# A change to a kernel

A Trainium2 kernel in raw Bass. Each change is traced through the code before it is run; then its result is given, and at the end why.

## The inputs

From the reference program:

~~~python
D_MODEL = 1024
BATCH = 1
SEQ = 1024
DEPTH = 1
DEC_BATCH = 1
DEC_SEQ = 32
PAST_LEN = 1024
CHUNK = 64
N_META = 16
HEAD_DIM = 64
FOX_HEADS = 8
SB_HEADS = 8
FOX_WIDTH = FOX_HEADS * HEAD_DIM
SB_WIDTH = SB_HEADS * HEAD_DIM
Q_BLOCK = 128
NORM_EPS = 1e-6
MASK_VALUE = -1e30
PEER_HEADS = 8
PEER_N_KEYS = 128
PEER_N_EXPERTS = PEER_N_KEYS * PEER_N_KEYS
PEER_DK = 256
PEER_HALF = PEER_DK // 2
PEER_TOPK = 16
PEER_BLOCK = 256
IN_SIZES = (FOX_WIDTH, FOX_WIDTH, FOX_WIDTH, FOX_HEADS, SB_WIDTH, SB_WIDTH, SB_WIDTH, D_MODEL, D_MODEL)
IN_WIDTH = sum(IN_SIZES)
SPLIT_POINTS = tuple(int(s) for s in np.cumsum(IN_SIZES)[:-1])
kernel_name = "gated_fox_stickbreak_peer_stream_step"
_drawn_inputs = setup_inputs
def setup_inputs(seed: int = 0) -> dict:
    key = jax.random.key(seed)
    ks = jax.random.split(key, 24)
    nrm = lambda k, shape, s=1.0: jax.random.normal(k, shape, jnp.float32) * s
    cache_len = N_META + PAST_LEN
    return {
        "x_prompt": nrm(ks[0], (BATCH, SEQ, D_MODEL)),
        "x_sample": nrm(ks[1], (DEC_BATCH, DEC_SEQ, D_MODEL)),
        "cache_fox_k": nrm(ks[2], (DEPTH, DEC_BATCH, cache_len, FOX_HEADS, HEAD_DIM)),
        "cache_fox_v": nrm(ks[3], (DEPTH, DEC_BATCH, cache_len, FOX_HEADS, HEAD_DIM)),
        "cache_fox_logf": jax.nn.log_sigmoid(2.0 + nrm(ks[4], (DEPTH, DEC_BATCH, cache_len, FOX_HEADS), 0.5)),
        "cache_sb_k": nrm(ks[5], (DEPTH, DEC_BATCH, cache_len, SB_HEADS, HEAD_DIM)),
        "cache_sb_v": nrm(ks[6], (DEPTH, DEC_BATCH, cache_len, SB_HEADS, HEAD_DIM)),
        "meta_tokens": nrm(ks[7], (N_META, D_MODEL)),
        "norm_mix": 1.0 + nrm(ks[8], (DEPTH, D_MODEL), 0.02),
        "w_in": nrm(ks[9], (DEPTH, D_MODEL, IN_WIDTH), D_MODEL ** -0.5),
        "b_forget": 2.0 + nrm(ks[10], (DEPTH, FOX_HEADS), 0.1),
        "fox_q_norm": 1.0 + nrm(ks[11], (DEPTH, HEAD_DIM), 0.02),
        "fox_k_norm": 1.0 + nrm(ks[12], (DEPTH, HEAD_DIM), 0.02),
        "w_o_fox": nrm(ks[13], (DEPTH, FOX_WIDTH, D_MODEL), FOX_WIDTH ** -0.5),
        "w_o_sb": nrm(ks[14], (DEPTH, SB_WIDTH, D_MODEL), SB_WIDTH ** -0.5),
        "w_out": nrm(ks[15], (DEPTH, D_MODEL, D_MODEL), D_MODEL ** -0.5),
        "norm_ffn": 1.0 + nrm(ks[16], (DEPTH, D_MODEL), 0.02),
        "w_peer_q": nrm(ks[17], (DEPTH, D_MODEL, PEER_HEADS * PEER_DK), D_MODEL ** -0.5),
        "peer_sub_keys_1": nrm(ks[18], (DEPTH, PEER_N_KEYS, PEER_HALF), PEER_HALF ** -0.5),
        "peer_sub_keys_2": nrm(ks[19], (DEPTH, PEER_N_KEYS, PEER_HALF), PEER_HALF ** -0.5),
        "expert_u": nrm(ks[20], (DEPTH, PEER_N_EXPERTS, D_MODEL), D_MODEL ** -0.5),
        "expert_v": nrm(ks[21], (DEPTH, PEER_N_EXPERTS, D_MODEL), PEER_HEADS ** -0.5),
    }
def setup_inputs(seed=0):
    import zlib
    import numpy as np
    out = dict(_drawn_inputs(seed))
    spreads = {}
    factors = {'cache_fox_logf': 74.27,
     'norm_mix': 2.693,
     'fox_q_norm': 5.33,
     'fox_k_norm': 3.129,
     'norm_ffn': 4.852}
    for name, (base, spread) in spreads.items():
        noise = np.random.default_rng([zlib.crc32(name.encode()), seed]).standard_normal(out[name].shape)
        drawn = base * np.exp(spread * noise) if base else spread * noise
        out[name] = __import__('jax').numpy.asarray(drawn.astype(out[name].dtype))
    for name, factor in factors.items():
        out[name] = (out[name] * factor).astype(out[name].dtype)
    return out
~~~

## The kernel

This version passes the check below. Parts that the changes do not touch are left out, as marked.

~~~python
from contextlib import ExitStack
import concourse.bass as bass
from concourse import mybir
F32 = mybir.dt.float32
F32R = mybir.dt.float32r
BF16 = mybir.dt.bfloat16
U32 = mybir.dt.uint32
ALU = mybir.AluOpType
ACT = mybir.ActivationFunctionType
AX = mybir.AxisListType
P = 128
D = 1024
KD = D // P
HEADS = 8
DH = 64
WID = HEADS * DH
META = 16
NP = META + 1024
NS = 32
PAST = META + 1024
KS = PAST + NS
T = NP + NS
TILES = -(-T // P)
LAST = T - (TILES - 1) * P
EPS = 1e-6
MASK = -1e30
KINDS = 2
BANK = 512
START = 1
NK = 128
TOPK = 16
PAIRS = HEADS // 2
PW = 2 * DH
LOT = 4
NU = 9
ND = 4
LOTS = NK // LOT
WAVES = (((0,),), ((1, 2),), ((3, 4),), ((5, 6),), ((7,), (8,)))
CHUNKS = 16
NW = 3
CW = 4 * BANK
def rows_of(t):
    return P if t < TILES - 1 else LAST
def query_rows(t):
    return P if t < TILES - 1 else NS
def row_parts(t):
    if t < TILES - 1:
        return [(0, 0, P, META + t * P)]
    return [(1, 0, NS, 0), (0, NS, META, 0)]
def positions(t):
    if t < TILES - 1:
        return [(0, P, META + t * P)]
    return [(0, NS, NP), (NS, META, 0)]
def store_rows(eng, dests, src, t, sem):
    parts = row_parts(t)
    for which, r0, n, at in parts:
        eng.dma_start(dests[which][at:at + n, :], src[r0:r0 + n, :]).then_inc(sem, 16)
    return 16 * len(parts)
class Chain:
    def __init__(self, eng, sem, base=0):
        self.eng, self.sem, self.base, self.n = eng, sem, base, 0
    def __call__(self, ins):
        self.n += 1
        ins.then_inc(self.sem, 1)
        self.eng.wait_ge(self.sem, self.base + self.n)
def project(nc, io, dram, keep, consts):
    cq = keep["cq"]
    ident = consts["ident"]
    CH = 10
    NST, NPS = 4, 4
    with ExitStack() as ctx:
        sb = lambda n, s, d=F32: ctx.enter_context(nc.sbuf_tensor(n, s, d))
        sem = lambda n: ctx.enter_context(nc.semaphore(n))
# ... lines 74 to 94 left out
        ps = [ctx.enter_context(nc.psum_tensor(f"ps{i}", [P, BANK], F32)) for i in range(NPS)]
        pt = [ctx.enter_context(nc.psum_tensor(f"pt{i}", [P, BANK], F32)) for i in range(2)]
        pf = ctx.enter_context(nc.psum_tensor("pf", [P, BANK], F32))
        pc = ctx.enter_context(nc.psum_tensor("pc", [P, BANK], F32))
# ... lines 99 to 130 left out
        QK = (0, 1, 3, 4)
# ... lines 132 to 146 left out
        with nc.Block() as block:
# ... lines 148 to 169 left out
            def _(pe):
                def forget():
                    pe.wait_ge(small_in, 96)
                    for t in range(TILES):
                        for k in range(KD):
                            mm = nc.tensor.matmul(pf[0:rows_of(t), t * HEADS:(t + 1) * HEADS],
                                                  xg[:, k, t * P:t * P + rows_of(t)], wff[:, k, :],
                                                  start=k == 0, stop=k == KD - 1)
                    mm.then_inc(ff_ready, 1)
                def turn(c, t):
                    n, r = turn_no[c, t], rows_of(t)
                    if c in (0, 1):
                        pe.wait_ge(normed, norm_no[c, t] + 1)
                    else:
                        pe.wait_ge(staged, tiles.index((c, t)) + 1)
                    if n >= 2:
                        pe.wait_ge(turned_out, n - 1)
                    slot = tiles.index((c, t)) % NST
                    for g in range(4):
                        mm = nc.tensor.transpose(pt[n % 2][:, g * P:g * P + r],
                                                 stage[0:r, slot, g * P:(g + 1) * P], ident[0:r, 0:r])
                    mm.then_inc(turned, 1)
                pe.wait_ge(xg_ready, KD)
                forget()
                for n, (c, t) in enumerate(tiles):
# ... lines 195 to 201 left out
                    mm.then_inc(proj_ready, 1)
                    if n and tiles[n - 1] in turn_no:
                        turn(*tiles[n - 1])
                pe.wait_ge(logf_ready, 1)
# ... lines 206 to 219 left out
            def _(act):
# ... lines 221 to 228 left out
                def root(c, t):
                    act.wait_ge(hms, norm_no[c, t] + 1)
                    nc.scalar.activation(hs[0:rows_of(t), 1, :], hs[0:rows_of(t), 0, :], ACT.Sqrt).then_inc(hrt, 1)
                def turn_out(c, t):
                    n, r = turn_no[c, t], rows_of(t)
                    act.wait_ge(turned, n + 1)
                    if n >= 2:
                        act.wait_ge(t_stored[n % 2], turn_stored[n - 2])
                    src = pt[n % 2][:].rearrange("p (g t) -> p g t", g=4)[:, :, 0:r]
                    dst = tst[:, n % 2, :].rearrange("p (g t) -> p g t", g=4)[:, :, 0:r]
                    nc.scalar.activation(dst, src, ACT.Copy, scale=DH ** -0.5 if c in (0, 3) else 1.0).then_inc(turned_out, 1)
                act.wait_ge(rstd_ready, 1)
                for n, (c, t) in enumerate(tiles):
# ... lines 242 to 250 left out
                    nc.scalar.activation(dst, ps[n % NPS][0:r, :], ACT.Sigmoid if c >= 6 else ACT.Copy,
                                         scale=rstd[0:r, t:t + 1]).then_inc(staged, 1)
                    if n and tiles[n - 1] in norm_no:
                        root(*tiles[n - 1])
                    if n >= 2 and tiles[n - 2] in turn_no:
                        turn_out(*tiles[n - 2])
                act.wait_ge(ffz_ready, 1)
# ... lines 258 to 322 left out
            def _(pool):
                def store_turned(c, t):
                    n, r = turn_no[c, t], rows_of(t)
                    pool.wait_ge(turned_out, n + 1)
                    for r0, w, at in positions(t):
                        pool.dma_start(scratch[c][:, at:at + w].rearrange("(g p) t -> p g t", p=P),
                                       tst[:, n % 2, :].rearrange("p (g t) -> p g t", g=4)[:, :, r0:r0 + w]).then_inc(t_stored[n % 2], 16)
                vs = 0
                for n, (c, t) in enumerate(tiles):
# ... lines 332 to 343 left out
                    if c >= 6:
                        pool.dma_start(dram["gates"][t * P:t * P + r, (c - 6) * BANK:(c - 5) * BANK],
                                       stage[0:r, n % NST, :]).then_inc(s_stored[n % NST], 16)
                    if n >= 2 and tiles[n - 2] in turn_no:
                        store_turned(*tiles[n - 2])
                pool.wait_ge(logf_ready, 1)
# ... lines 350 to 361 left out
def keys_of(t):
    return META + (t + 1) * P if t < TILES - 1 else KS
def key_blocks(t):
    if t < TILES - 1:
        return [(j, META + j * P, P) for j in range(t + 1)] + [(8, 0, META)]
    return [(j, META + j * P, P) for j in range(8)] + [(8, 0, META), (9, PAST, NS)]
def turn_groups(t):
    blocks = key_blocks(t)
    return [blocks[i:i + 4] for i in range(0, len(blocks), 4)]
class Plan:
    def __init__(self):
        self.units, self.pairs, self.cks = [], [], []
# ... lines 374 to 405 left out
        self.pair_last = [last(1, i) for i in range(len(self.pairs))]
        self.ck_last = [max(n for n, u in enumerate(self.units) if u[2] == i and u[-1] == 0) for i in range(len(self.cks))]
        self.pair_loaded, total = [], [0, 0]
        for i, (g, sub, hp) in enumerate(self.pairs):
            total[i % 2] += 16 * (12 if sub[0] == TILES - 1 else 8)
            self.pair_loaded.append(total[i % 2])
        self.tiles = [sum(subs, ()) for subs in WAVES]
        self.lots = {}
        for g in range(1, len(WAVES)):
            steps = [("attend", g, s) for s in range(self.end[g] - self.first[g])]
            steps += [("merge", g, s) for s in range(len(merge_steps(self.tiles[g])))]
            first, count = self.tiles[g - 1][0] * LOTS, len(self.tiles[g - 1]) * LOTS
            for i, step in enumerate(steps):
                self.lots[step] = range(first + i * count // len(steps), first + (i + 1) * count // len(steps))
        self.rest = range(self.tiles[-1][0] * LOTS, ALL_SLOTS // LOT)
    def on_dve(self, k):
        j = k % NK
        return j % LOT == 0 or (j % LOT == 1 and j // LOT % 2 == 1)
def merge_steps(tiles):
    steps = [("outputs",), ("y", 0), ("y", 1), ("merged",), ("h", 0), ("h", 1), ("norm",), ("turned",)]
    picks = [(hp, ti) for hp in range(PAIRS) for ti in range(len(tiles))]
    for h in range(HEADS):
        ready = [x for x in picks[:1] if x[0] < h // 2]
        steps.append(("queries", h, ready[0] if ready else None))
        picks = picks[len(ready):]
    steps += [("halves", x) for x in picks]
    return steps + [("experts", ti, part) for ti in range(len(tiles)) for part in range(EXPERT_PARTS)]
EXPERT_PARTS = 5
ALL_SLOTS = (TILES - 1) * NK + NK // 4
def tile_of(k):
    return min(k // NK, TILES - 1)
def slots_to(t):
    return (t + 1) * NK if t < TILES - 1 else ALL_SLOTS
def stream(nc, io, dram, keep, consts):
    plan = Plan()
# ... lines 441 to 445 left out
    with ExitStack() as ctx:
        sb = lambda n, s, d=F32: ctx.enter_context(nc.sbuf_tensor(n, s, d))
        sem = lambda n: ctx.enter_context(nc.semaphore(n))
# ... lines 449 to 452 left out
        diag = [sb(f"diag{i}", [P, P]) for i in range(ND)]
        rows_u = sb("rows_u", [P, 4, NK], U32)
        gw = sb("gw", [P, 4, NK])
        dots = [sb(f"dots{i}", [P, LOT]) for i in range(2)]
        gel = [sb(f"gel{i}", [P, LOT]) for i in range(2)]
        wgt = [sb(f"wgt{i}", [P, LOT]) for i in range(2)]
        skt = sb("skt", [P, 2, NK])
        o = [[sb(f"o{k}{i}", [P, WID]) for i in range(2)] for k in range(KINDS)]
        rows_pk = sb("rows_pk", [P, NK // 4], U32)
        gw_pk = sb("gw_pk", [P, NK // 4])
        sel = sb("sel", [P, NS])
        stat = sb("stat", [P, 2, 4])
# ... lines 465 to 494 left out
        qh = [carve(2, 2 * P) for _ in range(2)]
        rest = [carve(4, NK) for _ in range(2)]
        top = [carve(2, HEADS, TOPK) for _ in range(2)]
        idx = [carve(2, HEADS, TOPK).bitcast(U32) for _ in range(2)]
# ... lines 499 to 501 left out
        picked_e = carve(2, HEADS, TOPK)
        rows_f = carve(NK)
        sm = carve(2, HEADS)
        n2t = ot
# ... lines 506 to 508 left out
        pv = ctx.enter_context(nc.psum_tensor("pv", [P, D], F32))
        pb = ctx.enter_context(nc.psum_tensor("pb", [P, 6, BANK], F32))
# ... lines 511 to 548 left out
        def normed_row(t):
            return nr[t % 3] if t < TILES - 1 else nr[TILES % 3]
        def slot_index(k):
            t, j = tile_of(k), k - tile_of(k) * NK
            return rows_u[:, t % 4, j:j + 1] if t < TILES - 1 else rows_pk[:, j:j + 1]
        def lot_gates(b):
            t, j = tile_of(b * LOT), b * LOT - tile_of(b * LOT) * NK
            return gw[:, t % 4, j:j + LOT] if t < TILES - 1 else gw_pk[:, j:j + LOT]
        def wave_heads(g):
            return g * HEADS
        def banks_before(g):
            return PAIRS * plan.tiles[g][0]
# ... lines 561 to 570 left out
        with nc.Block() as block:
# ... lines 572 to 597 left out
                def load_ck(i):
                    g, sub, h = plan.cks[i]
                    if i >= 3:
                        sp.wait_ge(minimum, plan.kind_no[plan.ck_last[i - 3]] + 1)
                    w, r = keys_of(sub[-1]), query_rows(sub[0])
                    src = dram["c_p"] if sub[0] < TILES - 1 else dram["c_s"]
                    sp.dma_start(ck[i % 3][0:r, 0:w], src[h:h + 1, 0:w].to_broadcast([r, w])).then_inc(ck_in[i % 3], 16)
                def load_chunk(g, c):
                    n = g * CHUNKS + c
                    if n >= NW:
                        wait_chunk_used(sp, *divmod(n - NW, CHUNKS))
                    sp.dma_start(wring[n % NW], io["w_stream"][c]).then_inc(chunk_in[n % NW], 16)
# ... lines 610 to 647 left out
            def _(pool):
# ... lines 649 to 658 left out
                def store_tile(t):
                    r = query_rows(t)
                    pool.wait_ge(ended, t + 1)
                    dst = io["y_p"][t * P:(t + 1) * P, :] if t < TILES - 1 else io["y_s"]
                    pool.dma_start(dst, hb[0:r]).then_inc(y_stored, 16)
                def load_tile(t):
                    r = query_rows(t)
                    pool.wait_ge(h_stored, 16 * (plan.tiles[[t in x for x in plan.tiles].index(True)][-1] + 1))
                    if t:
                        pool.wait_ge(y_stored, 16 * t)
                    pool.dma_start(hb[0:r], dram["h"][t * P:t * P + r, :]).then_inc(h_in, 16)
                for k in range(slots):
                    t, j = tile_of(k), k - tile_of(k) * NK
                    if j == 0:
                        if t < TILES - 1:
# ... lines 674 to 676 left out
                    gather(k)
                    if j == 5 * LOT and t:
                        store_tile(t - 1)
                    if j == (12 if t < TILES - 1 else 7) * LOT:
                        load_tile(t)
                store_tile(TILES - 1)
                pool.wait_ge(y_stored, 16 * TILES)
            @block.tensor
            def _(pe):
                def scores(n):
                    g, pair, cki, hp, hh, t, ti, tj, k = plan.units[n]
                    r, w = query_rows(t), keys_of(t)
                    diag_at = w - r
                    half = slice(hh * DH, (hh + 1) * DH)
                    pe.wait_ge(pair_in[pair % 2], plan.pair_loaded[pair])
                    for m, c0, c1 in plan.pieces[n]:
                        if m >= 3:
                            kind, count = plan.taken[m - 3]
                            pe.wait_ge(piece_taken[kind], count)
                        masked = c1 > diag_at
                        mm = nc.tensor.matmul(pb[0:r, m % 3, 0:c1 - c0], qt[k][pair % 2][half, tj * P:tj * P + r],
                                              kt[k][pair % 2][half, c0:c1], start=True, stop=not masked)
                        if masked:
                            m0 = max(diag_at, c0)
                            mm = nc.tensor.matmul(pb[0:r, m % 3, m0 - c0:c1 - c0], ident_b[:, 0:r],
                                                  masks[:, k, m0 - diag_at:c1 - diag_at], start=False, stop=True)
                        mm.then_inc(scored, 1)
                def turn(n, group):
                    g, pair, cki, hp, hh, t, ti, tj, k = plan.units[n]
                    r = query_rows(t)
                    i, blocks = plan.turns[n][group]
                    if group == 0:
                        pe.wait_ge(probs, n + 1)
                    if i >= 2:
                        pe.wait_ge(turned_out, i - 1)
                    for j, (slot, c0, w) in enumerate(blocks):
                        mm = nc.tensor.transpose(pb[0:w, 3 + i % 2, j * P:j * P + r], prob[k][plan.kind_no[n] % 2][0:r, c0:c0 + w],
                                                 ident[0:r, 0:r])
                    mm.then_inc(turned, 1)
                def values(n):
                    g, pair, cki, hp, hh, t, ti, tj, k = plan.units[n]
                    r = query_rows(t)
                    pe.wait_ge(turned_out, plan.turns[n][-1][0] + 1)
                    if n:
                        pe.wait_ge(o_out, n)
                    blocks = key_blocks(t)
                    for j, (slot, c0, w) in enumerate(blocks):
                        mm = nc.tensor.matmul(po[0:r], probt[n % 2][0:w, slot, 0:r],
                                              vt[k][pair % 2][0:w, slot, hh * DH:(hh + 1) * DH],
                                              start=j == 0, stop=j == len(blocks) - 1)
                    mm.then_inc(summed_up, 1)
                def background(b):
                    t = tile_of(b * LOT)
                    for k in range(b * LOT, (b + 1) * LOT):
                        if plan.on_dve(k):
                            continue
                        n = pe_slots[k]
                        first, last = pe_slots[t * NK], pe_slots[slots_to(t)] - 1
                        if n == first and t:
                            pe.wait_ge(ended, t)
                        pe.wait_ge(uv_in[k % NU], 16 * (k // NU + 1))
                        pe.wait_ge(diag_made, n + 1)
                        for c in range(2):
                            mm = nc.tensor.matmul(pv[:, c * BANK:(c + 1) * BANK], diag[n % ND][:],
                                                  uv[k % NU][:, 1, c * BANK:(c + 1) * BANK], start=n == first, stop=n == last)
                        mm.then_inc(valued, 1)
                def fold():
                    pe.wait_ge(sel_made, 1)
                    pe.wait_ge(closed, TILES)
                    for c in range(2):
                        mm = nc.tensor.matmul(pb[0:NS, c, :], sel[:], held[(TILES - 1) % 2][:, c * BANK:(c + 1) * BANK], start=True, stop=True)
                    mm.then_inc(folded, 1)
                def beside(step):
                    for b in plan.lots.get(step, ()):
                        if b:
                            background(b - 1)
                def attend(g):
                    n0, units = plan.first[g], plan.end[g] - plan.first[g]
                    for s in range(-2, units + 2):
                        turns = len(plan.turns[n0 + s - 1]) if 0 < s <= units else 0
                        for i in range(turns):
                            turn(n0 + s - 1, i)
                        if s + 2 < units:
                            scores(n0 + s + 2)
                        if 2 <= s:
                            values(n0 + s - 2)
                        if 0 <= s < units:
                            beside(("attend", g, s))
                def merge(g):
                    tiles = plan.tiles[g]
                    nt = len(tiles)
                    width = sum(query_rows(t) for t in tiles)
                    chunk = lambda c: g * CHUNKS + c
                    def turn_outputs():
                        pe.wait_ge(o_out, plan.end[g])
                        for ti, t in enumerate(tiles):
                            r = query_rows(t)
                            if ti:
                                pe.wait_ge(ot_out, t)
                            for k in range(KINDS):
                                for f in range(4):
                                    mm = nc.tensor.transpose(pturn[:, k * 4 + f, 0:r], o[k][ti][0:r, f * P:(f + 1) * P], ident[0:r, 0:r])
                            mm.then_inc(o_turned, 1)
                    def project_outputs(c):
                        pe.wait_ge(ot_out, tiles[-1] + 1)
                        for k in range(KINDS):
                            n = chunk(c * 2 + k)
                            pe.wait_ge(chunk_in[n % NW], 16 * (n // NW + 1))
                            for ti, t in enumerate(tiles):
                                r = query_rows(t)
                                if c and k == 0:
                                    pe.wait_ge(merged, 2 * tiles[0] + ti + 1)
                                for f in range(4):
                                    mm = nc.tensor.matmul(pb[0:r, ti * 2 + k, :], ot[:, k * 4 + f, ti * P:ti * P + r],
                                                          wring[n % NW][:, f * BANK:(f + 1) * BANK], start=f == 0, stop=f == 3)
                                if k:
                                    mm.then_inc(y_ready, 1)
                            if k == 0:
                                mm.then_inc(chunk_used, 1)
                    def turn_merged():
                        for ti, t in enumerate(tiles):
                            r = query_rows(t)
                            pe.wait_ge(merged, 2 * tiles[0] + nt + ti + 1)
                            if ti:
                                pe.wait_ge(mt_out, t)
                            for f in range(KD):
                                mm = nc.tensor.transpose(pturn[:, f, 0:r], gate[ti][0:r, 0, f * P:(f + 1) * P], ident[0:r, 0:r])
                            mm.then_inc(m_turned, 1)
                    def project_merged(c):
                        pe.wait_ge(mt_out, tiles[-1] + 1)
                        for half in range(2):
                            n = chunk(4 + c * 2 + half)
                            pe.wait_ge(chunk_in[n % NW], 16 * (n // NW + 1))
                            for ti, t in enumerate(tiles):
                                r = query_rows(t)
                                for f in range(4):
                                    mm = nc.tensor.matmul(pb[0:r, ti * 2 + c, :], mt[:, half * 4 + f, ti * P:ti * P + r],
                                                          wring[n % NW][:, f * BANK:(f + 1) * BANK],
                                                          start=half == 0 and f == 0, stop=half == 1 and f == 3)
                                if half:
                                    mm.then_inc(h_ready, 1)
                            if half == 0:
                                mm.then_inc(chunk_used, 1)
                    def turn_normed():
                        for ti, t in enumerate(tiles):
                            r = query_rows(t)
                            pe.wait_ge(nr_ready, t + 1)
                            if ti:
                                pe.wait_ge(n2_out, t)
                            for f in range(KD):
                                mm = nc.tensor.transpose(pturn[:, f, 0:r], nr[t % 3][0:r, f * P:(f + 1) * P], ident[0:r, 0:r])
                            mm.then_inc(n_turned, 1)
                    def queries(h):
                        n = chunk(8 + h)
                        if h == 0:
                            pe.wait_ge(n2_out, tiles[-1] + 1)
                        pe.wait_ge(chunk_in[n % NW], 16 * (n // NW + 1))
                        if h >= 2:
                            pe.wait_ge(q_out, wave_heads(g) + h - 1)
                        for half in range(2):
                            for f in range(KD):
                                mm = nc.tensor.matmul(pb[:, 4 + h % 2, half * 2 * P:half * 2 * P + width],
                                                      wring[n % NW][:, (f * 2 + half) * P:(f * 2 + half + 1) * P], n2t[:, f, 0:width],
                                                      start=f == 0, stop=f == KD - 1)
                        mm.then_inc(q_ready, 1)
                    def scores_of(h):
                        pe.wait_ge(q_out, wave_heads(g) + h + 1)
                        for ti, t in enumerate(tiles):
                            r = query_rows(t)
                            i = h // 2 * nt + ti
                            if h % 2 == 0 and i >= 4:
                                pe.wait_ge(s_used, banks_before(g) + i - 3)
                            for half in range(2):
                                mm = nc.tensor.matmul(pb[0:r, i % 4, (h % 2 * 2 + half) * P:(h % 2 * 2 + half + 1) * P],
                                                      qh[h % 2][:, half, ti * P:ti * P + r], skt[:, half, :], start=True, stop=True)
                            if h % 2:
                                mm.then_inc(s_ready, 1)
                        if h % 2 == 0:
                            mm.then_inc(s_made, 1)
                    for s, step in enumerate(merge_steps(tiles)):
                        if step[0] == "outputs":
                            turn_outputs()
                        elif step[0] == "y":
                            project_outputs(step[1])
                        elif step[0] == "merged":
                            turn_merged()
                        elif step[0] == "h":
                            project_merged(step[1])
                        elif step[0] == "turned":
                            turn_normed()
                        elif step[0] == "queries":
                            h = step[1]
                            queries(h)
                            if h:
                                scores_of(h - 1)
                            if h == HEADS - 1:
                                scores_of(h)
                        beside(("merge", g, s))
                pe.wait_ge(sk_in, 32)
                for g in range(len(WAVES)):
                    attend(g)
                    merge(g)
                for b in plan.rest:
                    background(b - 1)
                background(plan.rest[-1])
                fold()
            @block.scalar
            def _(act):
                step = Chain(act, act_step)
                def magnitudes(n):
                    g, pair, cki, hp, hh, t, ti, tj, k = plan.units[n]
                    r, w, i = query_rows(t), keys_of(t), plan.kind_no[n]
                    if k == 0:
                        return
                    if i >= 2:
                        before = plan.unit_of[1, i - 2]
                        act.wait_ge(turned, plan.turns[before][-1][0] + 1)
                        act.wait_ge(exponent, i - 1)
                    z, mag = prob[1][i % 2], low[i % 2]
                    for m, c0, c1 in plan.pieces[n]:
                        act.wait_ge(scored, m + 1)
                        nc.scalar.activation(z[0:r, c0:c1], pb[0:r, m % 3, 0:c1 - c0], ACT.Copy)
                        nc.scalar.activation(mag[0:r, c0:c1], pb[0:r, m % 3, 0:c1 - c0], ACT.Abs).then_inc(piece_taken[1], 1)
                    act.wait_ge(piece_taken[1], plan.taken[plan.pieces[n][-1][0]][1])
                    step(nc.scalar.activation(mag[0:r, 0:w], mag[0:r, 0:w], ACT.Exp, scale=-1.0))
                    nc.scalar.activation(mag[0:r, 0:w], mag[0:r, 0:w], ACT.Ln, bias=1.0).then_inc(magnitude, 1)
                def probabilities(n):
                    g, pair, cki, hp, hh, t, ti, tj, k = plan.units[n]
                    r, w, i = query_rows(t), keys_of(t), plan.kind_no[n]
                    p = prob[k][i % 2][0:r, 0:w]
                    if k == 0:
                        act.wait_ge(minimum, i + 1)
                        nc.scalar.activation(p, p, ACT.Exp, scale=-1.0, bias=stat[0:r, i % 2, 0:1],
                                             accum_out=stat[0:r, i % 2, 1:2]).then_inc(probs, 1)
                    else:
                        act.wait_ge(exponent, i + 1)
                        nc.scalar.activation(p, p, ACT.Exp).then_inc(probs, 1)
                def turn_out(n):
                    r = query_rows(plan.units[n][5])
                    if n >= 2:
                        act.wait_ge(summed_up, n - 1)
                    for i, blocks in plan.turns[n]:
                        act.wait_ge(turned, i + 1)
                        whole = [slot for slot, c0, w in blocks if w == P]
                        copies = [(j, slot, w) for j, (slot, c0, w) in enumerate(blocks) if w < P]
                        src = pb[:, 3 + i % 2, :].rearrange("p (j q) -> p j q", q=P)
                        if whole:
                            ins = nc.scalar.activation(probt[n % 2][:, whole[0]:whole[-1] + 1, 0:r], src[:, 0:len(whole), 0:r], ACT.Copy)
                        for j, slot, w in copies:
                            ins = nc.scalar.activation(probt[n % 2][0:w, slot, 0:r], src[0:w, j, 0:r], ACT.Copy)
                        ins.then_inc(turned_out, 1)
                def take_output(n):
                    g, pair, cki, hp, hh, t, ti, tj, k = plan.units[n]
                    r, i, h = query_rows(t), plan.kind_no[n], hp * 2 + hh
                    if k == 0:
                        act.wait_ge(inverted, i + 1)
                    act.wait_ge(summed_up, n + 1)
                    nc.scalar.activation(o[k][ti][0:r, h * DH:(h + 1) * DH], po[0:r], ACT.Copy,
                                         scale=1.0 if k else stat[0:r, i % 2, 2:3]).then_inc(o_out, 1)
                def diagonals(b):
                    act.wait_ge(weighted, b + 1)
                    for k in range(b * LOT, (b + 1) * LOT):
                        if plan.on_dve(k):
                            continue
                        n = pe_slots[k]
                        if n >= ND:
                            act.wait_ge(valued, n - ND + 1)
                        nc.scalar.activation(diag[n % ND][:], ident[:], ACT.Copy,
                                             scale=wgt[b % 2][:, k % LOT:k % LOT + 1]).then_inc(diag_made, 1)
                def gelus(b):
                    act.wait_ge(dotted, (b + 1) * LOT)
                    if b >= 2:
                        act.wait_ge(weighted, b - 1)
                    nc.scalar.activation(gel[b % 2][:], dots[b % 2][:], ACT.Gelu).then_inc(gelu, 1)
                def ahead(step):
                    for b in list(plan.lots.get(step, ()))[:1]:
                        if b:
                            diagonals(b - 1)
                def behind(step):
                    for i, b in enumerate(plan.lots.get(step, ())):
                        if i:
                            diagonals(b - 1)
                        gelus(b)
                def attend(g):
                    n0, units = plan.first[g], plan.end[g] - plan.first[g]
                    nc.scalar.preload_act_table_set("natural_log_exp_and_others")
                    for s in range(-2, units + 2):
                        inside = 0 <= s < units
                        if inside:
                            ahead(("attend", g, s))
                        if 0 < s <= units:
                            turn_out(n0 + s - 1)
                        if 0 <= s + 1 < units:
                            magnitudes(n0 + s + 1)
                        if inside:
                            probabilities(n0 + s)
                            behind(("attend", g, s))
                            if plan.lots.get(("attend", g, s), ()):
                                nc.scalar.preload_act_table_set("natural_log_exp_and_others")
                        if s >= 2:
                            take_output(n0 + s - 2)
                def merge(g):
                    tiles = plan.tiles[g]
                    width = sum(query_rows(t) for t in tiles)
                    def take_outputs():
                        for ti, t in enumerate(tiles):
                            r = query_rows(t)
                            act.wait_ge(o_turned, t + 1)
                            nc.scalar.activation(ot[:, :, ti * P:ti * P + r], pturn[:, :, 0:r], ACT.Copy).then_inc(ot_out, 1)
                    def take_merged():
                        for ti, t in enumerate(tiles):
                            r = query_rows(t)
                            act.wait_ge(m_turned, t + 1)
                            nc.scalar.activation(mt[:, :, ti * P:ti * P + r], pturn[:, :, 0:r], ACT.Copy).then_inc(mt_out, 1)
                    def norm():
                        for ti, t in enumerate(tiles):
                            r = query_rows(t)
                            act.wait_ge(h_added, 2 * tiles[0] + len(tiles) + ti + 1)
                            if t >= 3:
                                act.wait_ge(dotted, slots_to(t - 3))
                            row = nr[t % 3][0:r]
                            nc.scalar.activation(row, xh[ti][0:r], ACT.Square, accum_out=st[0:r, 0:1]).then_inc(h_sq, 1)
                            act.wait_ge(h_ms, t + 1)
                            nc.scalar.activation(st[0:r, 2:3], st[0:r, 1:2], ACT.Sqrt).then_inc(h_rt, 1)
                            act.wait_ge(h_rs, t + 1)
                            nc.scalar.activation(row, xh[ti][0:r], ACT.Copy, scale=st[0:r, 3:4]).then_inc(h_normed, 1)
                    def take_normed():
                        for ti, t in enumerate(tiles):
                            r = query_rows(t)
                            act.wait_ge(n_turned, t + 1)
                            nc.scalar.activation(n2t[:, :, ti * P:ti * P + r], pturn[:, :, 0:r], ACT.Copy).then_inc(n2_out, 1)
                    def take_queries(h):
                        act.wait_ge(q_ready, wave_heads(g) + h + 1)
                        if h >= 2 and h % 2 == 0:
                            act.wait_ge(s_made, g * PAIRS + h // 2)
                        if h >= 2 and h % 2:
                            act.wait_ge(s_ready, banks_before(g) + h // 2 * len(tiles))
                        nc.scalar.activation(qh[h % 2][:, :, 0:width], pb[:, 4 + h % 2, :].rearrange("p (a q) -> p a q", a=2)[:, :, 0:width],
                                             ACT.Copy).then_inc(q_out, 1)
                    for s, step in enumerate(merge_steps(tiles)):
                        ahead(("merge", g, s))
                        if step[0] == "outputs":
                            take_outputs()
                        elif step[0] == "merged":
                            take_merged()
                        elif step[0] == "norm":
                            norm()
                        elif step[0] == "turned":
                            take_normed()
                        elif step[0] == "queries":
                            take_queries(step[1])
                        elif step[0] == "experts" and step[2] == EXPERT_PARTS - 2:
                            t = tiles[step[1]]
                            r = query_rows(t)
                            act.wait_ge(shifted, t + 1)
                            nc.scalar.activation(ex[0:r], ex[0:r], ACT.Exp).then_inc(expd, 1)
                        behind(("merge", g, s))
                for g in range(len(WAVES)):
                    attend(g)
                    merge(g)
                for b in plan.rest:
                    diagonals(b - 1)
                    gelus(b)
                diagonals(plan.rest[-1])
            @block.vector
            def _(dve):
                step = Chain(dve, dve_step)
                count = [0]
                def mark(ins):
                    ins.then_inc(picked, 1)
                    count[0] += 1
                    return count[0]
                def invert(n):
                    g, pair, cki, hp, hh, t, ti, tj, k = plan.units[n]
                    if k:
                        return
                    r, i = query_rows(t), plan.kind_no[n]
                    dve.wait_ge(probs, n + 1)
                    nc.vector.reciprocal(stat[0:r, i % 2, 2:3], stat[0:r, i % 2, 1:2]).then_inc(inverted, 1)
                def exponents(n):
                    g, pair, cki, hp, hh, t, ti, tj, k = plan.units[n]
                    r, w, i, h = query_rows(t), keys_of(t), plan.kind_no[n], hp * 2 + hh
                    p = prob[k][i % 2]
                    if k == 0:
                        dve.wait_ge(ck_in[cki % 3], 16 * (cki // 3 + 1))
                        if i >= 2:
                            dve.wait_ge(turned, plan.turns[plan.unit_of[0, i - 2]][-1][0] + 1)
                        for m, c0, c1 in plan.pieces[n]:
                            dve.wait_ge(scored, m + 1)
                            nc.vector.scalar_tensor_tensor(out=p[0:r, c0:c1], in0=ck[cki % 3][0:r, c0:c1], scalar=cq[0:r, t, h:h + 1],
                                                           in1=pb[0:r, m % 3, 0:c1 - c0], op0=ALU.subtract,
                                                           op1=ALU.subtract).then_inc(piece_taken[0], 1)
                        dve.wait_ge(piece_taken[0], plan.taken[plan.pieces[n][-1][0]][1])
                        nc.vector.tensor_reduce(stat[0:r, i % 2, 0:1], p[0:r, 0:w], AX.X, ALU.min).then_inc(minimum, 1)
                    else:
                        dve.wait_ge(magnitude, i + 1)
                        z, mag = p[0:r, 0:w], low[i % 2][0:r, 0:w]
                        step(nc.vector.scalar_tensor_tensor(out=mag, in0=z, scalar=0.0, in1=mag, op0=ALU.max, op1=ALU.add))
                        step(nc.vector.tensor_tensor_scan(soft[0:r, 0:w][:, ::-1], ones[0:r, 0:1].to_broadcast([r, w]), mag[:, ::-1], 0.0,
                                                          ALU.mult, ALU.add))
                        nc.vector.tensor_tensor(z, z, soft[0:r, 0:w], ALU.subtract).then_inc(exponent, 1)
                def dot(b):
                    row = normed_row(tile_of(b * LOT))
                    for k in range(b * LOT, (b + 1) * LOT):
                        dve.wait_ge(uv_in[k % NU], 16 * (k // NU + 1))
                        u = uv[k % NU][:, 0, :]
                        nc.vector.tensor_tensor_reduce(out=u, in0=u, in1=row[:], scale=1.0, scalar=0.0, op0=ALU.mult, op1=ALU.add,
                                                       accum_out=dots[b % 2][:, k % LOT:k % LOT + 1]).then_inc(dotted, 1)
                def weigh(b):
                    t = tile_of(b * LOT)
                    w = wgt[b % 2]
                    dve.wait_ge(gelu, b + 1)
                    if b >= 2:
                        dve.wait_ge(diag_made, pe_slots[(b - 1) * LOT])
                        dve.wait_ge(summed, dve_slots[(b - 1) * LOT])
                    nc.vector.tensor_tensor(w[:], gel[b % 2][:], lot_gates(b), ALU.mult).then_inc(weighted, 1)
                    dve.wait_ge(weighted, b + 1)
                    if b * LOT - t * NK == LOT and t:
                        close(t - 1)
                    for k in range(b * LOT, (b + 1) * LOT):
                        if not plan.on_dve(k):
                            continue
                        n, v = dve_slots[k], uv[k % NU][:, 1, :]
                        if n:
                            dve.wait_ge(summed, n)
                        if k % NK == 0:
                            nc.vector.tensor_scalar(held[t % 2][:], v, w[:, k % LOT:k % LOT + 1], None, ALU.mult).then_inc(summed, 1)
                        else:
                            nc.vector.scalar_tensor_tensor(out=held[t % 2][:], in0=v, scalar=w[:, k % LOT:k % LOT + 1], in1=held[t % 2][:],
                                                           op0=ALU.mult, op1=ALU.add).then_inc(summed, 1)
                def close(t):
                    dve.wait_ge(h_in, 16 * (t + 1))
                    dve.wait_ge(summed, dve_slots[slots_to(t)])
                    nc.vector.tensor_tensor(hb[:], hb[:], held[t % 2][:], ALU.add).then_inc(closed, 1)
                    dve.wait_ge(closed, t + 1)
                    dve.wait_ge(valued, pe_slots[slots_to(t)])
                    nc.vector.tensor_tensor(hb[:], hb[:], pv[:], ALU.add).then_inc(ended, 1)
                def close_samples():
                    t = TILES - 1
                    row = held[t % 2]
                    dve.wait_ge(valued, pe_slots[ALL_SLOTS])
                    dve.wait_ge(summed, dve_slots[ALL_SLOTS])
                    nc.vector.tensor_tensor(row[:], row[:], pv[:], ALU.add).then_inc(closed, 1)
                    dve.wait_ge(h_in, 16 * TILES)
                    dve.wait_ge(folded, 1)
                    nc.vector.tensor_tensor(hb[0:NS].rearrange("p (c n) -> p c n", c=2), hb[0:NS].rearrange("p (c n) -> p c n", c=2),
                                            pb[0:NS, 0:2, :], ALU.add).then_inc(ended, 1)
                def lots(step):
                    for b in plan.lots.get(step, ()):
                        dot(b)
                        weigh(b)
                def attend(g):
                    n0, units = plan.first[g], plan.end[g] - plan.first[g]
                    for s in range(-2, units + 2):
                        inside = 0 <= s < units
                        if 0 < s <= units:
                            invert(n0 + s - 1)
                        if 0 <= s + 1 < units:
                            exponents(n0 + s + 1)
                        if inside:
                            lots(("attend", g, s))
                def top16(values, scores, left, index):
                    rows = range(len(values))
                    first = [mark(nc.vector.max(values[i][:, 0:8], scores[i])) for i in rows]
                    taken = []
                    for i in rows:
                        dve.wait_ge(picked, first[i])
                        mark(nc.vector.max_index(index[i][:, 0:8], values[i][:, 0:8], scores[i]))
                        taken.append(mark(nc.vector.match_replace(left[i], values[i][:, 0:8], scores[i], -3.0e38)))
                    second = []
                    for i in rows:
                        dve.wait_ge(picked, taken[i])
                        second.append(mark(nc.vector.max(values[i][:, 8:16], left[i])))
                    for i in rows:
                        dve.wait_ge(picked, second[i])
                        last = mark(nc.vector.max_index(index[i][:, 8:16], values[i][:, 8:16], left[i]))
                    return last
                def pick_halves(g, hp, ti):
                    t = plan.tiles[g][ti]
                    r = query_rows(t)
                    i = hp * len(plan.tiles[g]) + ti
                    dve.wait_ge(s_ready, banks_before(g) + i + 1)
# ... lines 1159 to 1164 left out
                def pick_experts(t, ti, part):
# ... lines 1166 to 1187 left out
                    else:
                        numbers(r, 1)
                        last = mark(nc.vector.scalar_tensor_tensor(out=rows_f[0:r], in0=picked_e[0:r, 0].rearrange("p h k -> p (h k)"),
                                                                   scalar=float(NK), in1=picked_e[0:r, 1].rearrange("p h k -> p (h k)"),
                                                                   op0=ALU.mult, op1=ALU.add))
                        dve.wait_ge(picked, last)
# ... lines 1194 to 1203 left out
                def numbers(r, i):
# ... lines 1205 to 1211 left out
                    dve.wait_ge(picked, last)
                def merge(g):
                    tiles = plan.tiles[g]
                    def merge_rows(c):
                        cols = slice(c * BANK, (c + 1) * BANK)
                        for ti, t in enumerate(tiles):
                            r = query_rows(t)
                            dve.wait_ge(gates_in[ti], 16 * (g + 1 if ti == 0 else g))
                            dve.wait_ge(y_ready, 2 * tiles[0] + c * len(tiles) + ti + 1)
                            for k in range(KINDS):
                                ins = nc.vector.tensor_tensor(gate[ti][0:r, k, cols], gate[ti][0:r, k, cols], pb[0:r, ti * 2 + k, :], ALU.mult)
                                if k == 0:
                                    ins.then_inc(dve_step, 1)
                                    step.n += 1
                            step(ins)
                            nc.vector.tensor_tensor(gate[ti][0:r, 0, cols], gate[ti][0:r, 0, cols], gate[ti][0:r, 1, cols],
                                                    ALU.add).then_inc(merged, 1)
                    def add_rows(c):
                        cols = slice(c * BANK, (c + 1) * BANK)
                        for ti, t in enumerate(tiles):
                            r = query_rows(t)
                            dve.wait_ge(x_in[ti], 16 * (g + 1 if ti == 0 else g))
                            dve.wait_ge(h_ready, 2 * tiles[0] + c * len(tiles) + ti + 1)
                            nc.vector.tensor_tensor(xh[ti][0:r, cols], xh[ti][0:r, cols], pb[0:r, ti * 2 + c, :], ALU.add).then_inc(h_added, 1)
                    def norm():
                        dve.wait_ge(g_in, 16 * (g + 1))
                        for ti, t in enumerate(tiles):
                            r = query_rows(t)
                            dve.wait_ge(h_sq, t + 1)
                            nc.vector.tensor_scalar(st[0:r, 1:2], st[0:r, 0:1], 1.0 / D, EPS, ALU.mult, ALU.add).then_inc(h_ms, 1)
                            dve.wait_ge(h_rt, t + 1)
                            nc.vector.reciprocal(st[0:r, 3:4], st[0:r, 2:3]).then_inc(h_rs, 1)
                            dve.wait_ge(h_normed, t + 1)
                            nc.vector.tensor_tensor(nr[t % 3][0:r], nr[t % 3][0:r], g_row[0:r], ALU.mult).then_inc(nr_ready, 1)
                    for s, name in enumerate(merge_steps(tiles)):
                        if name[0] == "y":
                            merge_rows(name[1])
                        elif name[0] == "h":
                            add_rows(name[1])
                        elif name[0] == "norm":
                            norm()
                        elif name[0] == "queries" and name[2]:
                            pick_halves(g, *name[2])
                        elif name[0] == "halves":
                            pick_halves(g, *name[1])
                        elif name[0] == "experts":
                            pick_experts(tiles[name[1]], name[1], name[2])
                        lots(("merge", g, s))
                step(nc.vector.memset(ones[:], 1.0))
                nc.vector.tensor_reduce(sel[:], ident[:].rearrange("p (s t) -> p t s", s=4), AX.X, ALU.add).then_inc(sel_made, 1)
                for g in range(len(WAVES)):
                    attend(g)
                    merge(g)
                for b in plan.rest:
                    dot(b)
                    weigh(b)
                close_samples()
def constants(nc, consts):
    with ExitStack() as ctx:
        made = ctx.enter_context(nc.semaphore("made"))
# ... lines 1272 to 1286 left out
def build(nc, io):
# ... lines 1288 to 1291 left out
    dram = {n: nc.dram_tensor(f"scratch_{n}", list(s), F32, kind="Internal").ap() for n, s in dram.items()}
    consts, keep = {}, {}
    with ExitStack() as ctx:
        def sb(group, n, s, d=F32):
            group[n] = ctx.enter_context(nc.sbuf_tensor(n, s, d))
# ... lines 1297 to 1304 left out
OUTPUTS = [
# ... lines 1306 to 1313 left out
def kernel(**inputs):
# ... lines 1315 to 1340 left out
    io = {n: nc.dram_tensor(n, list(v.shape), mybir.dt.from_np(v.dtype), kind="ExternalInput").ap() for n, v in arrays.items()}
    for n, shape, _ in OUTPUTS:
        io[n] = nc.dram_tensor(f"out_{n}", list(shape), F32, kind="ExternalOutput").ap()
# ... lines 1344 to 1347 left out
~~~

## The check

Each version is built for the chip and then run in the instruction-level simulator with its race detector on. The run must end, and the outputs must be finite and agree with the reference within bounds. A version can fail by a data race, a semaphore race, a deadlock, NaN or inf, wrong values, a read of memory that it has not written, or a refusal by the build. The simulator fills memory that was never written with NaN and refuses most reads of bytes that still belong to an earlier tile.

## Change 1, to the kernel above

~~~diff
--- before.py
+++ after.py
@@ -746,13 +746,18 @@
                     for c in range(2):
                         mm = nc.tensor.matmul(pb[0:NS, c, :], sel[:], held[(TILES - 1) % 2][:, c * BANK:(c + 1) * BANK], start=True, stop=True)
                     mm.then_inc(folded, 1)
-                def beside(step):
-                    for b in plan.lots.get(step, ()):
+                def in_front(step):
+                    for b in list(plan.lots.get(step, ()))[:1]:
                         if b:
                             background(b - 1)
+                def behind(step):
+                    for b in list(plan.lots.get(step, ()))[1:]:
+                        background(b - 1)
                 def attend(g):
                     n0, units = plan.first[g], plan.end[g] - plan.first[g]
                     for s in range(-2, units + 2):
+                        if 0 <= s < units:
+                            in_front(("attend", g, s))
                         turns = len(plan.turns[n0 + s - 1]) if 0 < s <= units else 0
                         for i in range(turns):
                             turn(n0 + s - 1, i)
@@ -761,7 +766,7 @@
                         if 2 <= s:
                             values(n0 + s - 2)
                         if 0 <= s < units:
-                            beside(("attend", g, s))
+                            behind(("attend", g, s))
                 def merge(g):
                     tiles = plan.tiles[g]
                     nt = len(tiles)
@@ -854,6 +859,7 @@
                         if h % 2 == 0:
                             mm.then_inc(s_made, 1)
                     for s, step in enumerate(merge_steps(tiles)):
+                        in_front(("merge", g, s))
                         if step[0] == "outputs":
                             turn_outputs()
                         elif step[0] == "y":
@@ -871,7 +877,7 @@
                                 scores_of(h - 1)
                             if h == HEADS - 1:
                                 scores_of(h)
-                        beside(("merge", g, s))
+                        behind(("merge", g, s))
                 pe.wait_ge(sk_in, 32)
                 for g in range(len(WAVES)):
                     attend(g)
~~~

### Trace

1. The diff, hunk by hunk.
 - Hunk 1: `beside(step)` becomes `in_front(step)`, which calls `background(b - 1)` for the first lot of the step, and `behind(step)`, which does so for the later lots. In `attend`, `in_front` comes before `turn`. Touched: TensorE order, `pv`, `diag`, `uv`, `valued`, `diag_made`, `uv_in`, `ended`.
 - Hunk 2: at the end of an `attend` step, `beside` becomes `behind`.
 - Hunk 3: in `merge`, `in_front(("merge", g, s))` comes before the step's work.
 - Hunk 4: at the end of a `merge` step, `beside` becomes `behind`.

2. Does every lot still get exactly one `background` call, in order? The slices `[:1]` and `[1:]` partition each range. `if b` guards only the first element. In `[1:]`, b is at least 1, because lot 0 can only be the first lot of its range. The order of lots is unchanged, so accumulation in `pv` (start at `n == first`, stop at `n == last`) sees the same sequence. `plan.rest` is untouched. Closed by the slices.

3. Operands: the matmul still reads `diag[n % ND]` and `uv[k % NU]` and writes `pv`, a tensor of its own beside `pb`. The waits `uv_in >= 16 * (k // NU + 1)` and `diag_made >= n + 1` travel inside `background`, so an earlier call cannot read an unready diagonal or row. The `ended` wait before the tile's first matmul also travels, so VectorE's read of `pv` in `close` stays separated from the next tile's writes. No race arises from the move. What remains is whether those waits can be met from the new place.

4. First trips, wave g=1. The outputs `o[k][ti]` take every head, kind and tile, so a two-tile wave has 2*8*2 = 32 units. `merge_steps` for two tiles gives 8 + 8 queries + 2 halves (six of the eight picks ride on h = 2..7) + 10 expert parts = 28. That makes 60 steps. For g=1, `first` = 0 and `count` = 32, so step i holds `range(i*32//60, (i+1)*32//60)`: none or one lot. Step 1 (0..1) holds lot 0, skipped by `if b`. Step 3 (1..2) holds lot 1, so TensorE starts s=3 with `background(0)`.
 - It needs `diag_made` for lot 0. ScalarE's `ahead` at s=3 is also the first thing in its step, and waits `weighted >= 1`.
 - VectorE reached that in its step s=1, after `exponents(n0+2)`, whose scores TensorE issued at s=0, and after `gelu >= 1`.
 - ScalarE's `gelus(0)` at s=1 follows `turn_out(n0)`, whose turns TensorE issued at s=1, before s=3.
 All are earlier steps, so this trip proceeds.

5. Does `diagonals` stall on `valued`? It waits `valued >= n - ND + 1`. A lot has at most three TensorE slots (j%4 = 1, 2, 3, with j%4 = 1 given to VectorE in odd lots). With ND = 4, the third slot of a lot waits only for slots of earlier lots. TensorE has already passed those or is doing them without help from the same step. This edge closes.

6. A middle trip in `merge` of g=1: `in_front` before `project_outputs`, `queries` and the rest needs only `weighted >= b`, i.e. lot b-1, whose `gelus` and `weigh` lie in an earlier step. All lots here are of tile 0, where `if n == first and t` never fires. No stall on printed lines. `gather`, `wait_chunk_used` and parts of the picking code are left out; their bodies are not judged.

7. Now the tile boundary. `background` has:
 `if n == first and t: pe.wait_ge(ended, t)`.
 Who raises `ended` to t? `close(t - 1)` does, called from `weigh(b)` when `b * LOT - t * NK == LOT`, i.e. b = 32t+1. The first TensorE slot of tile t is k = 128t+1, in lot 32t, processed by `background(32t)`, which runs for b = 32t+1. So the wait is met only by VectorE's `weigh(32t+1)`, which belongs to the same step, and not to an earlier one as in step 4.

8. Where does lot 33 fall (t=1)? For g=2, `first` = `tiles[1][0] * LOTS` = 1*32 = 32, and `count` = 2*32 = 64 over 60 steps. Step 0: range(32+0, 32+64//60) = range(32, 33). Step 1: range(33, 32+128//60) = range(33, 34). Lot 33 is the first and only lot of `("attend", 2, 1)`. Even a slightly different total of steps, from 33 up to 64, would give the same step 1 first lot.

9. Can the wait be met at `attend(2)`, s=1? Each queue, traced:
 - TensorE: `in_front(("attend", 2, 1))` calls `background(32)`. k=128 is on VectorE (j=0). k=129 has n == first and t=1, so it waits `ended >= 1`. Everything behind it on this queue, including `turn(n0, i)` and `scores(n0+3)`, is held.
 - VectorE: at s=1 `invert(n0)` and `exponents(n0+2)` can go (scores of n0+2 came at s=0). `lots` then runs `dot(33)` and `weigh(33)`. `weigh(33)` first waits `gelu >= 34`, and only later calls `close(0)`.
 - ScalarE: at s=1 `ahead` does `diagonals(32)`, needing `weighted >= 33` from step 0, which holds. Next is `turn_out(n0)`, which waits `turned >= i + 1` for the turns of unit n0. `gelus(33)` lies in `behind`, after `turn_out`.
 - The turns of n0 are issued by TensorE only at s=1 (`turn(n0 + s - 1, i)`), now behind the held matmul.
 The cycle: TensorE waits for `ended`, which needs `close(0)`, which needs `gelu` 34, which needs `turn_out(n0)`, which needs `turned`, which TensorE has not issued.

10. Does any earlier credit break the cycle? `ended` is raised only in `close` and `close_samples`, and `close(0)` is its first increment. `turned` counts each turn group once, and indices `i` run on across units, so older groups cannot supply n0's count. The old placement put `background(32)` after the turns, scores and values of s=1, so `turned` was already on its way. That protection went with the move.

11. Remaining boundaries: lot 65 (t=2) is offset 33 of 64; step 31 is range(32+33, 32+34), so it is first again, at `attend` s=31, with the same cycle. It is never reached.

12. Weighing: buffers, banks, lot order and operands all stay sound, and wave g=1 runs through. At `attend(2)`, s=1, a wait cycle over three in-order queues appears on every schedule, with no race or bad value before it on printed lines. The forecast is a deadlock.

Verdict before the run: it deadlocks (chance of passing: 3 in 100).

### Result

The version deadlocked.

~~~text
DeadlockException: Deadlock detected!
simulate(): machine quiescent with 8 timeline(s) still parked — deadlock:
  Core 0: PE waits for DVE, DVE waits for ACT, ACT waits for PE.
  Core 0: PE is stuck at I-8674 (EventSemaphore, just before kernel.py:740): ended (Sem212) is 0 and must be >= 1. DVE I-21296 (TensorTensor, kernel.py:1119) would add 1, but comes 5 instructions after I-21288, where DVE is stuck; 8 more instructions would add to it.
  Core 0: DVE is stuck at I-21288 (EventSemaphore, just before kernel.py:1098): gelu (Sem202) is 33 and must be >= 34. ACT I-15613 (Activation, kernel.py:956) would add 1, but comes 5 instructions after I-15606, where ACT is stuck; 230 more instructions would add to it.
  Core 0: ACT is stuck at I-15606 (Activation, kernel.py:930): turned_b (Sem153) is 48 and must be >= 49. PE I-8690 (Matmult, kernel.py:713) would add 1, but comes 13 instructions after I-8674, where PE is stuck; 223 more instructions would add to it.
  Core 0: PL is stuck at I-3383 (RegisterMove, just before kernel.py:655): valued (Sem206) is 80 and must be >= 81. PE I-8676 (Matmult, kernel.py:740) would add 1, but comes 2 instructions after I-8674, where PE is stuck; 579 more instructions would add to it.
  Core 0: SP is stuck at I-2490 (DMACopy, kernel.py:584): summed_up (Sem155) is 48 and must be >= 56. PE I-8728 (Matmult, kernel.py:724) would add 1, but comes 41 instructions after I-8674, where PE is stuck; 95 more instructions would add to it.
~~~

## Trying a fix

Step 9 already found this cycle. PE stands at `ended` 0 of 1 (line 740), DVE at `gelu` 33 of 34, and ACT at `turned_b` 48 of 49, which is unit n0's turn. Only the lot that opens a tile needs its own step's `weigh`, so only that lot must follow the turns.

~~~diff
--- before.py
+++ after.py
@@ -749,9 +749,10 @@
                 def in_front(step):
                     for b in list(plan.lots.get(step, ()))[:1]:
-                        if b:
+                        if b and b % LOTS != 1:
                             background(b - 1)
                 def behind(step):
-                    for b in list(plan.lots.get(step, ()))[1:]:
-                        background(b - 1)
+                    for i, b in enumerate(plan.lots.get(step, ())):
+                        if i or b % LOTS == 1:
+                            background(b - 1)
                 def attend(g):
                     n0, units = plan.first[g], plan.end[g] - plan.first[g]
~~~

Lots 33, 65 and the later tile openers run after their step's turns, scores and values, as before the change. Lot 1 moves too, harmlessly. Every other front lot needs diagonals whose `weigh` lies in an earlier step. Each call still occurs once and in order, so `pv` sums are unchanged. No buffer or count is added. The left-out `gather` waits are the remaining risk, likely met by slots consumed in earlier lots. Chance of passing: 93 in 100.

The patched version passed the check.

The pass confirms that the cycle is gone and that the left-out `gather` waits, which the forecast guessed at, are met; it was not run on a chip. The patch cures the fault. It gives up the front place of lots 33, 65, 97, 129, 161 and 193, and of lot 1, whose `background(0)` never waits for `ended`. The forecast's "turns, scores and values" is too broad. Lots 33, 97 and 161 lie at s=1, where `values` has not started. Lots 65, 129 and 193 lie at s=31, where `scores` is over. The turns stand ahead of each of the six. Lots 225 and 257 are in `plan.rest`, outside the steps. The try's "Only the lot that opens a tile needs its own step's `weigh`" holds among the first lots of a step. A later lot b of a step needs `weigh(b - 1)` of that same step too, and `behind` already puts it after the turns.

## Why change 1 failed

The deciding rule is in the code: queues in order with counted waits, so a wait must not stand ahead of work that its own producer needs. Before the change, `beside` came last in the step, and the turns that ScalarE needs were already issued. The Trainium skill's "Debugging Trainium Hangs" names unsatisfiable waits as a hang cause, so a chip would hang too (not run).

The trace in hindsight. Steps 7 to 9 decided it, and the message's values for the three semaphores of the cycle match the cycle traced.

Step 10 is false in "after the turns, scores and values of s=1": `values` is called only `if 2 <= s`, so at s=1 only turns and scores preceded `beside`. The protection it describes is otherwise real: `turn(n0, 0)` stood ahead of `background(32)`.

Step 9's claim that `exponents(n0+2)` can go rested on the unit order, which is left out: a unit with k = 1 would need `magnitude`, behind `turn_out(n0)`. VectorE's stop at `gelu` settles that it got past. Step 6's reservation about the left-out bodies was settled for wave 1 by the failing run; the patched version's pass shows that their waits are met in the later waves too, with the tile openers moved back.

To carry over. When background work moves to the front of a step on one in-order queue, check each wait inside it, including those taken only at a tile's first slot, for a producer that depends, directly or through other queues, on work now queued behind it.
